# A change to a kernel

A Trainium2 kernel in Tile. Each change is traced through the code before it is run; then its result is given, and at the end why.

## The inputs

From the reference program:

~~~python
D_MODEL = 1024
BATCH = 1
SEQ = 256
DEPTH = 2
CHUNK = 64
N_A_LAYERS = DEPTH // 2
N_B_LAYERS = DEPTH - N_A_LAYERS
EPS = 1e-6
MA_HEADS = 8
MA_QK = 64
MA_V = D_MODEL // MA_HEADS
MA_CONV = 4
MA_QK_COLS = 2 * MA_HEADS * MA_QK
MA_PROJ = MA_QK_COLS + 2 * D_MODEL + 2 * MA_HEADS
SB_HEADS = 16
SB_DIM = D_MODEL // SB_HEADS
SB_BLOCK = 128
PEER_HEADS = 8
PEER_NKEYS = 128
PEER_EXPERTS = PEER_NKEYS * PEER_NKEYS
PEER_QDIM = 256
PEER_TOPK = 16
PEER_BLOCK = 128
PLE_DIM = 256
N_MIXERS = 2
D_FF = 2816
FFN_HALF = 0.5
MLA_HEADS = 16
MLA_Q_RANK = 512
MLA_KV_RANK = 256
MLA_NOPE = 64
MLA_ROPE = 32
MLA_V = 64
ROPE_THETA = 10000.0
FOX_HEADS = 16
FOX_HEAD_DIM = 64
Q_BLOCK = 128
N_MLA_LAYERS = (DEPTH + N_MIXERS - 1) // N_MIXERS
N_FOX_LAYERS = DEPTH // N_MIXERS
_drawn_inputs = setup_inputs
def setup_inputs(seed=0):
    out = dict(first_inputs(seed))
    for name, value in second_inputs(seed + 1).items():
        if name != "x":
            out[name + "_2"] = value
    return out
def setup_inputs(seed=0):
    import zlib
    import numpy as np
    out = dict(_drawn_inputs(seed))
    spreads = {}
    factors = {'ada_b': 3.315,
     'norm_mix_g': 6.409,
     'norm_ffn_g': 4.495,
     'ma_hnorm_g': 7.991,
     'kv_ada_b': 8.0,
     'kv_norm_g': 8.0,
     'k_norm_g': 8.0,
     'sb_q_norm_g': 8.0,
     'mla_g_q_lat_2': 3.612,
     'mla_g_qn_2': 3.76,
     'mla_g_kn_2': 3.477,
     'fox_g_qn_2': 3.949,
     'fox_g_kn_2': 3.056,
     'g_ple_2': 5.648}
    for name, (base, spread) in spreads.items():
        noise = np.random.default_rng([zlib.crc32(name.encode()), seed]).standard_normal(out[name].shape)
        drawn = base * np.exp(spread * noise) if base else spread * noise
        out[name] = __import__('jax').numpy.asarray(drawn.astype(out[name].dtype))
    for name, factor in factors.items():
        out[name] = (out[name] * factor).astype(out[name].dtype)
    return out
~~~

## The kernel

This version passes the check below. Parts that the changes do not touch are left out, as marked.

~~~python
import itertools as it
import math
from contextlib import ExitStack
import numpy as np
import concourse.bass as bass
import concourse.tile as tile
from concourse import mybir
F32 = mybir.dt.float32
F32R = mybir.dt.float32r
F16 = mybir.dt.float16
BF16 = mybir.dt.bfloat16
I32 = mybir.dt.int32
U32 = mybir.dt.uint32
AF = mybir.ActivationFunctionType
OP = mybir.AluOpType
AX = mybir.AxisListType
P = 128
S = 256
D = 1024
NK = D // P
EPS = 1e-6
BIG = 1e30
GROUPS = (44, 44, 40)
GSC = 16384.0
TB = 8
FFC = 22
TWO_PI_A = 6.28125
TWO_PI_B = 1.9350051879882812e-03
TWO_PI_C = 3.0198303e-07
MAGIC = 12582912.0
COLS = {}
ROWS = {}
def _col(name, n):
    COLS[name] = (sum(w for _, w in COLS.values()), n)
def _row(name, n):
    ROWS[name] = (sum(w for _, w in ROWS.values()), n)
# ... lines 37 to 58 left out
NCOL = sum(w for _, w in COLS.values())
# ... lines 60 to 62 left out
NROW = sum(w for _, w in ROWS.values())
C_ID, C_ONE, C_TRIU, C_NTRIL, C_MN, C_MT, C_MTS, C_IOTA, C_SEL = 0, 128, 256, 384, 512, 640, 768, 896, 1024
NCONST = 1024 + 8 * 128
# ... lines 66 to 79 left out
class Kern:
    def __init__(self, ctx, tc, I, out):
        self.tc, self.nc, self.I, self.out = tc, tc.nc, I, out
        nc = self.nc
        self.cpool = ctx.enter_context(tc.tile_pool(name="cpool", bufs=1))
        self.xpool = ctx.enter_context(tc.tile_pool(name="xpool", bufs=1))
        self.tpool = ctx.enter_context(tc.tile_pool(name="tpool", bufs=1))
        self.wpool = ctx.enter_context(tc.tile_pool(name="wpool", bufs=1))
        self.spool = ctx.enter_context(tc.tile_pool(name="spool", bufs=2))
        self.psum = ctx.enter_context(tc.tile_pool(name="psum", bufs=4, space=bass.MemoryType.PSUM))
        self.uid = 0
        self.consts = self.cpool.tile([P, 512 + 384], F32, name="consts")
# ... lines 92 to 96 left out
        self.cb = self.cpool.tile([P, 4, P], BF16, name="cb")
        self.iota = self.cpool.tile([P, P], F16, name="iota")
        self.cols = self.cpool.tile([P, NCOL], F32, name="cols")
        self.rows = self.cpool.tile([P, NROW], F32, name="rows")
        self.eps = self.cpool.tile([P, 1], F32, name="eps")
# ... lines 102 to 106 left out
        io = self.spool.tile([P, P], F32, name="io", tag="io", bufs=1)
# ... lines 108 to 111 left out
        self.identb, self.mN, self.mT, self.mTS = (self.cb[:, i, :] for i in range(4))
    def col(self, name, i=0, n=None):
        o, w = COLS[name]
        n = w - i if n is None else n
        return self.cols[:, o + i:o + i + n]
    def row(self, name):
        o, w = ROWS[name]
        return self.rows[:, o:o + w]
    def ps(self, tag="mm"):
        self.uid += 1
        t = self.psum.tile([P, 512], F32, tag=tag, name=f"ps_{tag}_{self.uid}")
        return t
    def small(self, n, tag, dt=F32):
        self.uid += 1
        return self.spool.tile([P, n], dt, tag=tag, name=f"{tag}_{self.uid}")
    def units(self, src, u):
        nc = self.nc
        L = src.shape[1]
        per = max(1, 2048 // u)
        o = 0
        while o < L:
            n = min(per * u, L - o)
            self.uid += 1
            raw = self.wpool.tile([P, 2048], F32, tag="raw", bufs=3, name=f"raw_{self.uid}")
# ... lines 136 to 139 left out
    def split(self, raw):
        nc = self.nc
        u = raw.shape[1]
        self.uid += 1
        hi = self.wpool.tile([P, 1024], F32R, tag="whi", bufs=3, name=f"whi_{self.uid}")
        lo = self.wpool.tile([P, 1024], F32R, tag="wlo", bufs=3, name=f"wlo_{self.uid}")
        nc.scalar.copy(hi[:, 0:u], raw)
        nc.vector.tensor_sub(lo[:, 0:u], raw, hi[:, 0:u])
        return hi[:, 0:u], lo[:, 0:u]
    def lin_m(self, xT, nk, srcs, ncol, evac):
        nc = self.nc
        xh, xl = xT
        kk = min(nk, 2)
        for nb, src in enumerate(srcs):
            pt = [self.ps("acc"), self.ps("acc")]
            k = 0
            for hi, lo in self.units(src, kk * ncol):
                for i in range(kk):
                    wh, wl = hi[:, i * ncol:(i + 1) * ncol], lo[:, i * ncol:(i + 1) * ncol]
                    for tb in range(2):
                        t = slice(tb * P, tb * P + P)
                        o = pt[tb][:, 0:ncol]
                        nc.tensor.matmul(o, xh[:, k, t], wh, start=(k == 0), stop=False)
                        nc.tensor.matmul(o, xh[:, k, t], wl, start=False, stop=False)
                        nc.tensor.matmul(o, xl[:, k, t], wh, start=False, stop=(k == nk - 1))
                    k += 1
            for tb in range(2):
                evac(nb, tb, pt[tb][:, 0:ncol])
    def lin_s(self, xT, hi, lo, m, o):
        nc = self.nc
        xh, xl = xT
        for k in range(NK):
            wh, wl = hi[:, k * m:(k + 1) * m], lo[:, k * m:(k + 1) * m]
            nc.tensor.matmul(o, wh, xh[:, k, :], start=(k == 0), stop=False)
            nc.tensor.matmul(o, wh, xl[:, k, :], start=False, stop=False)
            nc.tensor.matmul(o, wl, xh[:, k, :], start=False, stop=(k == NK - 1))
    def xT_tiles(self, nk):
        self.uid += 1
        hi = self.tpool.tile([P, NK, S], F32R, tag="xhi", bufs=1, name=f"xhi_{self.uid}")
        lo = self.tpool.tile([P, NK, S], F32R, tag="xlo", bufs=1, name=f"xlo_{self.uid}")
        return hi, lo
    def transpose_split(self, nat, nk, gain=None, shift=None):
        nc = self.nc
        hi, lo = self.xT_tiles(nk)
        for c0 in range(0, nk, 2):
# ... lines 185 to 199 left out
            else:
                self.uid += 1
                tmp = self.spool.tile([P, 512], F32, tag="tsp", name=f"tsp_{self.uid}")
# ... lines 203 to 208 left out
    def rstd(self, ss, out, n):
        nc = self.nc
        w = ss.shape[1]
        self.uid += 1
        sd = self.spool.tile([P, 16], F32, tag="sd", name=f"sd_{self.uid}")
        nc.scalar.activation(sd[:, 0:w], ss, AF.Sqrt, bias=self.eps, scale=1.0 / n)
        nc.vector.reciprocal(out, sd[:, 0:w])
    def normed(self, x, n):
# ... lines 217 to 219 left out
        buf = self.wpool.tile([P, 2048], F32, tag="raw", bufs=3, name=f"xn_{self.uid}")
# ... lines 221 to 228 left out
    def norm_T(self, gain, shift=None):
        xn = self.normed(self.x, D)
        return self.transpose_split(lambda tb, c: xn[tb][:, c * P:(c + 1) * P], NK, gain, shift)
    def residual(self, gate):
        nc = self.nc
        def evac(nb, tb, ps):
            xs = self.x[tb][:, nb * 512:(nb + 1) * 512]
            if isinstance(gate, float):
                nc.vector.scalar_tensor_tensor(xs, ps, gate, xs, OP.mult, OP.add)
            elif gate is None:
                nc.vector.tensor_add(xs, ps, xs)
            else:
                self.uid += 1
                t = self.spool.tile([P, 512], F32, tag="tsp", name=f"tsp_{self.uid}")
                nc.vector.tensor_mul(t, ps, gate[:, nb * 512:(nb + 1) * 512])
                nc.vector.tensor_add(xs, xs, t)
        return evac
    def ada_acc(self, src, cs):
        nc = self.nc
        self.uid += 1
        acc = self.wpool.tile([P, D], F32, tag="ada", bufs=1, name=f"ada_{self.uid}")
        for k0 in range(0, NK, 2):
            self.uid += 1
            raw = self.wpool.tile([P, 2048], F32, tag="raw", bufs=3, name=f"raw_{self.uid}")
            nc.sync.dma_start(raw.rearrange("p (k n) -> p k n", k=2),
                              src[k0 * P:(k0 + 2) * P, :].rearrange("(k p) n -> p k n", p=P))
            for i in range(2):
                k = k0 + i
                r = raw[:, i * D:(i + 1) * D]
                if k == 0:
                    nc.vector.tensor_scalar(acc, r, cs[:, 0:1], None, OP.mult)
                else:
                    nc.vector.scalar_tensor_tensor(acc, r, cs[:, k:k + 1], acc, OP.mult, OP.add)
        return acc
    def ada_col(self, src, bias, out):
        nc = self.nc
        acc = self.ada_acc(src, self.cs)
        ps = self.ps()
        for c in range(NK):
            nc.tensor.matmul(ps[:, c:c + 1], acc[:, c * P:(c + 1) * P], self.ones[:, 0:1], start=True, stop=True)
        nc.vector.tensor_add(out, ps[:, 0:NK], bias)
    def ada_scale(self, src, bias, g, out):
        nc = self.nc
        sc = self.small(NK, "adas")
        self.ada_col(src, bias, sc)
        nc.vector.scalar_tensor_tensor(out, sc, 1.0, g, OP.add, OP.mult)
    def ada_bcast(self, src, brow, out):
        nc = self.nc
        acc = self.ada_acc(src, self.cs)
        self.uid += 1
        for h in range(2):
            self.uid += 1
            hs = slice(h * 512, (h + 1) * 512)
            br = self.spool.tile([P, 512], F32, tag="tsp", name=f"adab_{self.uid}")
            nc.scalar.dma_start(br[0:1, :], brow[:, hs])
            nc.vector.tensor_add(acc[0:1, hs], acc[0:1, hs], br[0:1, :])
            ps = self.ps()
            nc.tensor.matmul(ps, self.ones, acc[:, h * 512:(h + 1) * 512], start=True, stop=True)
            nc.scalar.copy(out[:, h * 512:(h + 1) * 512], ps)
    def ada_layer(self, l):
        nc = self.nc
        w = self.I["ada_w"]
        b = self.I["ada_b"]
        m = self.mod[l]
        def src(e):
            return w[l, :, e * D:(e + 1) * D]
        def cb(e):
            return self.col(f"ada_b{l}", e * 8, 8)
        def brow(e):
            return b[l:l + 1, e * D:(e + 1) * D]
        yield self.ada_col(src(0), cb(0), m["sh1"])
        yield self.ada_scale(src(1), cb(1), self.col(f"norm_mix_g{l}"), m["a1"])
        yield self.ada_bcast(src(2), brow(2), m["g1"])
        yield self.ada_col(src(3), cb(3), m["sh2"])
        yield self.ada_scale(src(4), cb(4), self.col(f"norm_ffn_g{l}"), m["a2"])
        yield self.ada_bcast(src(5), brow(5), m["g2"])
    def log_sigmoid(self, out, x, pool, w, n):
        nc = self.nc
        a = pool.tile([w, n], F32, name=f"lsa_{self.uid}")
        e = pool.tile([w, n], F32, name=f"lse_{self.uid}")
        self.uid += 1
        nc.scalar.activation(a, x, AF.Abs)
        nc.scalar.activation(e, a, AF.Exp, scale=-1.0)
        nc.scalar.activation(a, e, AF.Ln, bias=1.0)
        nc.vector.scalar_tensor_tensor(out, x, 0.0, a, OP.min, OP.subtract)
    def cumsum(self, out, x, pool, w):
        nc = self.nc
        one = pool.tile([w, S], F32, name=f"one_{self.uid}")
        self.uid += 1
        nc.gpsimd.memset(one, 1.0)
        nc.vector.tensor_tensor_scan(out, one, x, 0.0, OP.mult, OP.add)
    def mlstm(self, ada):
        nc, I = self.nc, self.I
        m = self.mod[0]
        with self.tc.tile_pool(name="ml", bufs=1) as pl, self.tc.tile_pool(name="ml2", bufs=2) as p2:
            self.sel = pl.tile([8, 8, P], F32, name="sel")
            nc.scalar.dma_start(self.sel, I["consts"][0:8, C_SEL:C_SEL + 1024].rearrange("a (b c) -> a b c", b=8))
            hg = pl.tile([P, D], F32, name="hg")
            nc.scalar.dma_start(hg, I["hnorm_g"].to_broadcast([P, D]))
            kTz = pl.tile([P, 8, S], F32, name="kTz")
            nc.gpsimd.memset(kTz, 0.0)
            qT = pl.tile([P, 4, S], F32, name="qT")
            va = [pl.tile([P, 8, 130], F32, name=f"va{i}") for i in range(2)]
            og = [pl.tile([P, D], F32, name=f"og{i}") for i in range(2)]
            raw = [pl.tile([P, 8, 130], F32, name=f"rawn{i}") for i in range(2)]
            for i in range(2):
                nc.gpsimd.memset(va[i][:, :, 128:129], 1.0)
            xT = self.norm_T(m["a1"], m["sh1"])
            gw = pl.tile([P, NK * 64], F32, name="gw")
            nc.sync.dma_start(gw, I["ma_gate"])
# ... lines 339 to 341 left out
            iT = pl.tile([8, S], F32, name="iT")
            fT = pl.tile([8, S], F32, name="fT")
            B = pl.tile([8, S], F32, name="B")
            u = pl.tile([8, S], F32, name="u")
            M = pl.tile([8, S], F32, name="M")
            en = pl.tile([8, S], F32, name="en")
# ... lines 348 to 356 left out
            nat = pl.tile([P, 2, 2, 8], F32, name="nat")
# ... lines 358 to 363 left out
            for c in range(8):
# ... lines 365 to 367 left out
                buf = p2.tile([P, S + 3], F32, name="cbuf")
                nc.gpsimd.memset(buf[:, 0:3], 0.0)
                nc.scalar.copy(buf[:, 3:S + 3], ps[:, 0:S])
                y = p2.tile([P, S], F32, name="cy")
                cw = self.col("conv", c * 4, 4)
                nc.vector.tensor_scalar(y, buf[:, 0:S], cw[:, 0:1], None, OP.mult)
                for j in range(1, 4):
                    nc.vector.scalar_tensor_tensor(y, buf[:, j:j + S], cw[:, j:j + 1], y, OP.mult, OP.add)
                if c < 4:
                    nc.scalar.activation(qT[:, c, :], y, AF.Silu)
                else:
                    for h in range(2):
                        r = slice(h * 64, h * 64 + 64)
                        nc.scalar.activation(kTz[r, 2 * (c - 4) + h, :], y[r], AF.Silu)
            def ev_v(nb, tb, ps):
                nc.scalar.copy(va[tb][:, 4 * nb:4 * nb + 4, 0:128], ps.rearrange("p (a b) -> p a b", a=4))
            self.lin_m(xT, NK, [I["ma_vo"][i] for i in range(2)], 512, ev_v)
            for h in range(8):
# ... lines 386 to 391 left out
                E = p2.tile([P, 384], F32, name="E")
                nc.scalar.activation(E[:, 0:S], pm[:, 0:S], AF.Exp, bias=nat[:, 0, 0, h:h + 1], scale=-1.0)
                nc.scalar.activation(E[:, S:384], pm[:, S:384], AF.Exp, bias=nat[:, 0, 1, h:h + 1], scale=-1.0)
                pz = self.ps()
                nc.tensor.matmul(pz[:, 0:S], kTz[:, h, 0:P], qT[:, h // 2, :], start=True, stop=True)
                nc.tensor.matmul(pz[:, S:384], kTz[:, h, P:S], qT[:, h // 2, P:S], start=True, stop=True)
                Z = p2.tile([P, 384], F32, name="Z")
                nc.vector.scalar_tensor_tensor(Z, pz[:, 0:384], 0.125, E, OP.mult, OP.mult)
                pn = self.ps("acc")
                nc.tensor.matmul(pn[:, 0:129], Z[:, 0:P], va[0][:, h, 0:129], start=True, stop=True)
                nc.tensor.matmul(pn[:, 256:385], Z[:, P:S], va[0][:, h, 0:129], start=True, stop=False)
# ... lines 403 to 405 left out
            for _ in range(3):
                next(ada)
            def ev_o(nb, tb, ps):
                o = og[tb][:, nb * 512:(nb + 1) * 512]
                nc.scalar.activation(o, ps, AF.Sigmoid)
                nc.vector.tensor_mul(o, o, hg[:, nb * 512:(nb + 1) * 512])
            self.lin_m(xT, NK, [I["ma_vo"][2 + i] for i in range(2)], 512, ev_o)
            for tb in range(2):
# ... lines 414 to 419 left out
                sq = p2.tile([P, D], F32, name=f"sq{tb}", bufs=1)
# ... lines 421 to 428 left out
            yT = self.transpose_split(lambda tb, c: og[tb][:, c * P:(c + 1) * P], NK)
            self.lin_m(yT, NK, [I["ma_w_out"][i] for i in range(2)], 512, self.residual(m["g1"]))
    def head_rstd(self, src, H, dh, ss, tag="xn"):
        nc = self.nc
        self.uid += 1
        sq = self.hpool.tile([P, 1536], F32, tag="hsq", name=f"hsq_{self.uid}")
        s3 = sq[:, 0:H * dh].rearrange("p (h d) -> p h d", h=H)
        nc.scalar.activation(s3, src, AF.Square)
        nc.vector.tensor_reduce(ss, s3, AX.X, OP.add)
    def pv(self, po, h, v, a0, a1):
        nc = self.nc
        o = po[(h % 2) * 64:(h % 2) * 64 + 64]
        vs = slice(h * 64, h * 64 + 64)
        nc.tensor.matmul(o[:, 0:S], v[0][:, vs], a0, start=True, stop=False, skip_group_check=True)
        nc.tensor.matmul(o[:, P:S], v[1][:, vs], a1, start=False, stop=True, skip_group_check=True)
    def pv_out(self, po, yT, p):
        nc = self.nc
        nc.scalar.copy(yT[0][:, p, :], po[:, 0:S])
        nc.vector.tensor_sub(yT[1][:, p, :], po[:, 0:S], yT[0][:, p, :])
    def stick(self, ada):
        nc, I = self.nc, self.I
        m = self.mod[1]
        with self.tc.tile_pool(name="sk", bufs=1) as pl, self.tc.tile_pool(name="sk2", bufs=2) as p2, \
                self.tc.tile_pool(name="sk3", bufs=2) as self.hpool:
            kTz = pl.tile([P, 16, S], F32, name="kTz")
            nc.gpsimd.memset(kTz, 0.0)
            qT = pl.tile([P, 8, S], F32, name="qT")
            qk = [pl.tile([P, D], F32, name=f"qk{i}") for i in range(2)]
            v = [pl.tile([P, D], F32, name=f"v{i}") for i in range(2)]
            kg, qg = self.col("k_norm_g"), self.small(1, "qg")
            nc.vector.tensor_scalar(qg, self.col("sb_q_norm_g"), 0.125, None, OP.mult)
            def ev_qk(nb, tb, ps):
                p3 = ps.rearrange("p (a b) -> p a b", a=8)
                ss = self.small(16, "ss")
                self.head_rstd(p3, 8, 64, ss[:, 0:8])
                self.rstd(ss[:, 0:8], ss[:, 8:16], 64)
                o = qk[tb][:, nb * 512:(nb + 1) * 512].rearrange("p (a b) -> p a b", a=8)
                nc.vector.tensor_mul(o, p3, ss[:, 8:16][:, :, None].to_broadcast([P, 8, 64]))
            def ev_v(nb, tb, ps):
                nc.scalar.copy(v[tb][:, nb * 512:(nb + 1) * 512], ps)
            xn = self.normed(self.x, D)
            hk = self.transpose_split(lambda tb, c: xn[tb][:, c * P:(c + 1) * P], NK, self.kva, self.kvs)
            self.lin_m(hk, NK, [I["kv_w"][i] for i in range(2)], 512, ev_qk)
            for p in range(8):
# ... lines 473 to 477 left out
            self.lin_m(hk, NK, [I["kv_w"][2 + i] for i in range(2)], 512, ev_v)
            hq = self.transpose_split(lambda tb, c: xn[tb][:, c * P:(c + 1) * P], NK, m["a1"], m["sh1"])
            self.lin_m(hq, NK, [I["sb_w_q"][i] for i in range(2)], 512, ev_qk)
            for p in range(0, 8, 2):
# ... lines 482 to 487 left out
            next(ada)
            yT = self.xT_tiles(8)
            for p in range(8):
                z0, z1 = self.ps("acc"), self.ps("acc")
                for i in range(2):
                    h = 2 * p + i
# ... lines 494 to 499 left out
                for z, n, nm in ((z0, 512, "0"), (z1, 256, "1")):
                    a = p2.tile([P, n], F32, name="sa" + nm)
                    s_ = p2.tile([P, n], F32, name="ss" + nm)
                    nc.scalar.activation(a, z[:, 0:n], AF.Abs)
                    nc.scalar.activation(a, a, AF.Exp, scale=-1.0)
                    nc.scalar.activation(a, a, AF.Ln, bias=1.0)
                    nc.vector.scalar_tensor_tensor(s_, z[:, 0:n], 0.0, a, OP.max, OP.add)
                    sp.append(s_)
# ... lines 508 to 514 left out
                a0 = p2.tile([P, 512], F32, name="a0")
                a1 = p2.tile([P, 256], F32, name="a1")
                nc.scalar.activation(a0, z0, AF.Exp)
                nc.scalar.activation(a1, z1[:, 0:S], AF.Exp)
                po = self.ps()
                for i in range(2):
                    self.pv(po, 2 * p + i, v, a0[:, i * S:(i + 1) * S], a1[:, i * P:(i + 1) * P])
                self.pv_out(po, yT, p)
            next(ada)
            next(ada)
            self.lin_m(yT, NK, [I["sb_w_out"][i] for i in range(2)], 512, self.residual(m["g1"]))
    def attend(self, qT, kT, v, p2, yT):
        nc = self.nc
        for p in range(8):
            s0, s1 = self.ps("acc"), self.ps("acc")
            for i in range(2):
                h = 2 * p + i
                o0, o1 = s0[:, i * P:(i + 1) * P], s1[:, i * S:(i + 1) * S]
                nc.tensor.matmul(o0, qT[:, h, 0:P], kT[:, h, 0:P], start=True, stop=False, skip_group_check=True)
                nc.tensor.matmul(o0, self.identb, self.mN, start=False, stop=True, skip_group_check=True)
                nc.tensor.matmul(o1, qT[:, h, P:S], kT[:, h, :], start=True, stop=False, skip_group_check=True)
                nc.tensor.matmul(o1[:, P:S], self.identb, self.mN, start=False, stop=True, skip_group_check=True)
            st = self.small(12, "smx")
            nc.vector.tensor_reduce(st[:, 0:2], s0[:, 0:S].rearrange("p (a b) -> p a b", a=2), AX.X, OP.max, negate=True)
            nc.vector.tensor_reduce(st[:, 2:4], s1.rearrange("p (a b) -> p a b", a=2), AX.X, OP.max, negate=True)
            e0 = p2.tile([P, 2, P], F32, name="e0")
            e1 = p2.tile([P, 2, S], F32, name="e1")
            for i in range(2):
                nc.scalar.activation(e0[:, i, :], s0[:, i * P:(i + 1) * P], AF.Exp, bias=st[:, i:i + 1],
                                     accum_out=st[:, 4 + i:5 + i])
                nc.scalar.activation(e1[:, i, :], s1[:, i * S:(i + 1) * S], AF.Exp, bias=st[:, 2 + i:3 + i],
                                     accum_out=st[:, 6 + i:7 + i])
            nc.vector.reciprocal(st[:, 8:12], st[:, 4:8])
            for i in range(2):
                nc.vector.tensor_scalar(e0[:, i, :], e0[:, i, :], st[:, 8 + i:9 + i], None, OP.mult)
                nc.vector.tensor_scalar(e1[:, i, :], e1[:, i, :], st[:, 10 + i:11 + i], None, OP.mult)
            t0, t1 = self.ps(), self.ps()
            for i in range(2):
                nc.tensor.transpose(t0[:, i * S:i * S + P], e0[:, i, :], self.ident)
                nc.tensor.transpose(t0[:, i * S + P:(i + 1) * S], e1[:, i, 0:P], self.ident)
                nc.tensor.transpose(t1[:, i * P:(i + 1) * P], e1[:, i, P:S], self.ident)
            a0 = p2.tile([P, 512], F32, name="a0")
            a1 = p2.tile([P, 256], F32, name="a1")
            nc.scalar.copy(a0, t0)
            nc.vector.tensor_copy(a1, t1[:, 0:S])
            po = self.ps()
            for i in range(2):
                self.pv(po, 2 * p + i, v, a0[:, i * S:(i + 1) * S], a1[:, i * P:(i + 1) * P])
            self.pv_out(po, yT, p)
# ... lines 564 to 576 left out
    def mla(self):
        nc, I = self.nc, self.I
        with self.tc.tile_pool(name="mla", bufs=1) as pl, self.tc.tile_pool(name="mla2", bufs=2) as p2, \
                self.tc.tile_pool(name="mla3", bufs=1) as self.hpool:
# ... lines 581 to 583 left out
            for tb in range(2):
                pi = pl.tile([P, 1], I32, name=f"posi{tb}")
                pf = pl.tile([P, 1], F32, name=f"posf{tb}")
                nc.scalar.dma_start(pi, I["positions"][tb * P:(tb + 1) * P, :])
                nc.vector.tensor_copy(pf, pi)
                ang = pl.tile([P, 16], F32, name=f"ang{tb}")
                nc.vector.tensor_scalar(ang, self.row("inv_freq"), pf, None, OP.mult)
                sc = []
                for i, off in enumerate((0.0, math.pi / 2)):
                    kq = pl.tile([P, 16], F32, name=f"kq{tb}{i}")
                    r = pl.tile([P, 16], F32, name=f"sc{tb}{i}")
# ... lines 595 to 604 left out
                for w in ("q", "k"):
                    t4 = pl.tile([P, 4, 16], F32, name=f"t4{w}{tb}")
# ... lines 607 to 611 left out
            lat = [pl.tile([P, 768 + 32], F32, name=f"lat{i}") for i in range(2)]
            def ev_a(nb, tb, ps):
                nc.scalar.copy(lat[tb][:, 0:512], ps)
            def ev_b(nb, tb, ps):
                nc.scalar.copy(lat[tb][:, 512:800], ps)
# ... lines 617 to 620 left out
            q = [pl.tile([P, 16, 96], F32, name=f"q{i}") for i in range(2)]
            k = [pl.tile([P, 16, 96], F32, name=f"k{i}") for i in range(2)]
            v = [pl.tile([P, D], F32, name=f"v{i}") for i in range(2)]
            def ev_q(nb, tb, ps):
                nc.scalar.copy(q[tb].rearrange("p a b -> p (a b)")[:, nb * 512:(nb + 1) * 512], ps)
# ... lines 626 to 628 left out
            def ev_kv(nb, tb, ps):
                if nb < 2:
                    nc.scalar.copy(k[tb][:, nb * 8:(nb + 1) * 8, 0:64], ps.rearrange("p (a b) -> p a b", a=8))
                else:
                    nc.scalar.copy(v[tb][:, (nb - 2) * 512:(nb - 1) * 512], ps)
            self.lin_m(ckvT, 2, [I["mla_ukv"][i] for i in range(4)], 512, ev_kv)
            def rope(o1, o2, x1, x2, t4, H, nm):
                shp = [P, H, 16]
                def b(j):
                    return t4[:, j:j + 1, :].to_broadcast(shp)
                ta = p2.tile([P, H, 16], F32, name="ra" + nm)
                tb_ = p2.tile([P, H, 16], F32, name="rb" + nm)
                tc_ = p2.tile([P, H, 16], F32, name="rc" + nm)
# ... lines 642 to 647 left out
            for tb in range(2):
# ... lines 649 to 652 left out
                pe = p2.tile([P, 16, 32], F32, name="pe")
                rope(pe[:, :, 0:16], pe[:, :, 16:32], q[tb][:, :, 64:80], q[tb][:, :, 80:96], tab["q", tb], 16, "q")
                nc.scalar.copy(q[tb][:, :, 64:96], pe)
            qT = pl.tile([96, 16, S], F32, name="qT")
            self.heads96_T(q, qg, qT)
            for tb in range(2):
# ... lines 659 to 668 left out
                pe1 = p2.tile([P, 1, 32], F32, name="pe1")
# ... lines 670 to 672 left out
            kT = pl.tile([96, 16, S], F32, name="kT")
# ... lines 674 to 677 left out
    def fox(self):
        nc, I = self.nc, self.I
        with self.tc.tile_pool(name="fx", bufs=1) as pl, self.tc.tile_pool(name="fx2", bufs=2) as p2, \
                self.tc.tile_pool(name="fx3", bufs=2) as self.hpool:
# ... lines 682 to 685 left out
            q = [pl.tile([P, 16, 96], F32, name=f"q{i}") for i in range(2)]
            k = [pl.tile([P, 16, 96], F32, name=f"k{i}") for i in range(2)]
            v = [pl.tile([P, D], F32, name=f"v{i}") for i in range(2)]
# ... lines 689 to 693 left out
            fw = pl.tile([P, NK * 16], F32, name="fw")
# ... lines 695 to 698 left out
            fT = pl.tile([16, S], F32, name="fT")
            cT = pl.tile([16, S], F32, name="cT")
# ... lines 701 to 708 left out
            def ev(dst):
                def f(nb, tb, ps):
                    p3 = ps.rearrange("p (a b) -> p a b", a=8)
                    ss = self.small(16, "ss")
                    self.head_rstd(p3, 8, 64, ss[:, 0:8])
                    self.rstd(ss[:, 0:8], ss[:, 8:16], 64)
                    nc.vector.tensor_mul(dst[tb][:, nb * 8:(nb + 1) * 8, 0:64], p3,
                                         ss[:, 8:16][:, :, None].to_broadcast([P, 8, 64]))
                return f
            def ev_v(nb, tb, ps):
                nc.scalar.copy(v[tb][:, nb * 512:(nb + 1) * 512], ps)
            qT = pl.tile([96, 16, S], F32, name="qT")
            kT = pl.tile([96, 16, S], F32, name="kT")
# ... lines 722 to 729 left out
    def ffn(self, src, gain):
        nc = self.nc
        with self.tc.tile_pool(name="ff", bufs=2) as p2:
            hT = self.norm_T(gain)
            acc = [self.ps("acc") for _ in range(4)]
            def second(c, st):
                ah, al, wh, wl = st
                for tb in range(2):
                    t = slice(tb * P, tb * P + P)
                    for nh in range(2):
                        n = slice(nh * 512, nh * 512 + 512)
                        o = acc[tb * 2 + nh]
                        nc.tensor.matmul(o, ah[:, t], wh[:, n], start=(c == 0), stop=False)
                        nc.tensor.matmul(o, ah[:, t], wl[:, n], start=False, stop=False)
                        nc.tensor.matmul(o, al[:, t], wh[:, n], start=False, stop=(c == FFC - 1))
            prev = None
            for c in range(FFC):
# ... lines 747 to 752 left out
                sg = p2.tile([P, S], F32, name="sg")
                ac = p2.tile([P, S], F32, name="ac")
                ah = p2.tile([P, S], F32R, name="ah")
                al = p2.tile([P, S], F32R, name="al")
# ... lines 757 to 766 left out
    def ple(self, l):
        nc, I = self.nc, self.I
        with self.tc.tile_pool(name="pe", bufs=1) as pl:
            hT = self.norm_T(self.col(f"g_ple_{l}"))
            ga = [pl.tile([P, D], F32, name=f"ga{i}") for i in range(2)]
            pr = pl.tile([P, 2, S], F32, name="pr")
            ph = pl.tile([P, 2, S], F32R, name="ph")
            pw = pl.tile([P, 2, S], F32R, name="pw")
# ... lines 775 to 777 left out
            def ev_g(nb, tb, ps):
                nc.scalar.activation(ga[tb][:, nb * 512:(nb + 1) * 512], ps, AF.Sigmoid)
            def ev_p(nb, tb, ps):
                g = ga[tb][:, nb * 512:(nb + 1) * 512]
                xs = self.x[tb][:, nb * 512:(nb + 1) * 512]
                nc.vector.tensor_mul(g, ps, g)
                nc.vector.tensor_add(xs, xs, g)
            self.lin_m(hT, NK, [I["ple_gate"][l, i] for i in range(2)], 512, ev_g)
            self.lin_m((ph, pw), 2, [I["ple_proj"][l, i] for i in range(2)], 512, ev_p)
    def peer(self, l, extra=None):
        nc, I = self.nc, self.I
        m = self.mod[l]
        NG = len(GROUPS)
        J0 = [sum(GROUPS[:g]) for g in range(NG)]
        with ExitStack() as ctx:
            pool = ctx.enter_context(self.tc.tile_pool(name="pr", bufs=1))
            idx = {}
            for nm in ("iT", "jT", "gh", "gl"):
                idx[nm] = pool.tile([P, S], F16, name=f"{nm}_{l}")
            X = {}
            hT = self.norm_T(m["a2"], m["sh2"])
            rctx = ctx.enter_context(ExitStack())
            rp = rctx.enter_context(self.tc.tile_pool(name="rt", bufs=1))
            s_sb = [rp.tile([P, 16, P], F32, name=f"s_sb{i}_{l}") for i in range(2)]
            keys = rp.tile([P, 2, P], F32, name=f"keys_{l}")
            nc.scalar.dma_start(keys, I["peer_keys"][l])
            for c0 in range(0, 16, 4):
                pss = [self.ps("acc"), self.ps("acc")]
                for c in range(c0, c0 + 4):
# ... lines 807 to 809 left out
                    qs = rp.tile([P, S], F32, tag="qs", bufs=2, name=f"qs_{l}_{c}")
# ... lines 811 to 814 left out
                for tb in range(2):
                    nc.scalar.copy(s_sb[tb][:, c0:c0 + 4, :], pss[tb].rearrange("p (a b) -> p a b", a=4))
            def route():
                for tb in range(2):
                    yield from self.route(l, tb, s_sb[tb], rp, idx)
            def u_phase(g):
                X[g] = (pool2 if g % 2 else pool).tile([P, max(GROUPS), S], F32, tag="X", name=f"X{g}_{l}")
                for j0 in range(0, GROUPS[g], 2):
                    ps = self.ps()
                    for i, (hi, lo) in enumerate(self.units(I["peer_u"][l, (J0[g] + j0) // 2], 1024)):
                        self.lin_s(hT, hi, lo, P, ps[:, i * S:(i + 1) * S])
                    nc.scalar.activation(X[g][:, j0:j0 + 2, :].rearrange("p a b -> p (a b)"), ps, AF.Gelu)
                    yield
            def g_phase(g):
                gs = GROUPS[g]
                NQ = TB // 4
                for t0 in range(0, S, TB):
                    self.uid += 1
                    A = pool.tile([P, NQ, P, 4], F16, tag="A", bufs=2, name=f"A_{self.uid}")
                    E = pool.tile([P, NQ, max(GROUPS), 4], F16, tag="E", bufs=2, name=f"E_{self.uid}")
                    B = pool.tile([P, 2, NQ, max(GROUPS), 4], F16, tag="B", bufs=2, name=f"B_{self.uid}")
                    def tok(nm, n):
                        return idx[nm][:, t0:t0 + TB].rearrange("p (q t) -> p q t", t=4)[:, :, None, :].to_broadcast(
                            [P, NQ, n, 4])
                    nc.vector.tensor_tensor(A, self.iota4[:, None, :, :].to_broadcast([P, NQ, P, 4]), tok("iT", P),
                                            OP.is_equal)
                    io = self.iota4[:, None, J0[g]:J0[g] + gs, :].to_broadcast([P, NQ, gs, 4])
                    nc.vector.tensor_tensor(E[:, :, 0:gs, :], io, tok("jT", gs), OP.is_equal)
                    for s in range(2):
                        nc.vector.tensor_mul(B[:, s, :, 0:gs, :], E[:, :, 0:gs, :], tok(("gh", "gl")[s], gs))
                    ps = self.ps()
                    for i in range(TB):
                        o = ps[:, i * gs:(i + 1) * gs]
                        for s in range(2):
                            nc.tensor.matmul(o, A[:, i // 4, :, i % 4], B[:, s, i // 4, 0:gs, i % 4], start=(s == 0),
                                             stop=(s == 1))
                    xs = X[g][:, 0:gs, t0:t0 + TB]
                    nc.vector.scalar_tensor_tensor(xs, ps[:, 0:TB * gs].rearrange("p (t j) -> p j t", t=TB), 1.0 / GSC, xs,
                                                   OP.mult, OP.mult)
                    yield
            acc = []
            def v_phase(g):
                if g == 0:
                    acc.extend(self.ps("acc") for _ in range(4))
                gs = GROUPS[g]
                for j0 in range(0, gs, 2):
                    self.uid += 1
                    wh = pool.tile([P, 2, S], F32R, tag="wh", bufs=2, name=f"wh_{self.uid}")
                    wl = pool.tile([P, 2, S], F32R, tag="wl", bufs=2, name=f"wl_{self.uid}")
                    xs = X[g][:, j0:j0 + 2, :]
                    nc.scalar.copy(wh, xs)
                    nc.vector.tensor_sub(wl, xs, wh)
                    for i, (hi, lo) in enumerate(self.units(I["peer_v"][l, (J0[g] + j0) // 2], 1024)):
                        first, last = (g == 0 and j0 + i == 0), (g == NG - 1 and j0 + i == gs - 1)
                        for tb in range(2):
                            t = slice(tb * P, tb * P + P)
                            for nh in range(2):
                                n = slice(nh * 512, nh * 512 + 512)
                                o = acc[tb * 2 + nh]
                                nc.tensor.matmul(o, wh[:, i, t], hi[:, n], start=first, stop=False)
                                nc.tensor.matmul(o, wh[:, i, t], lo[:, n], start=False, stop=False)
                                nc.tensor.matmul(o, wl[:, i, t], hi[:, n], start=False, stop=last)
                    yield
            def par(a, b, na, nb_):
                ia = ib = 0
                while ia < na or ib < nb_:
                    if ib * na <= ia * nb_ and ib < nb_:
                        if next(b, 0) == 0:
                            pass
                        ib += 1
                    else:
                        next(a, 0)
                        ia += 1
                for _ in a:
                    pass
                for _ in b:
                    pass
            NB = S // TB
            none = iter(())
            par(u_phase(0), route(), GROUPS[0] // 2, 36)
            rctx.close()
            pool2 = ctx.enter_context(self.tc.tile_pool(name="pr2", bufs=1))
            for g in range(1, NG + 1):
                if g < NG:
                    par(u_phase(g), g_phase(0) if g == 1 else none, GROUPS[g] // 2, NB)
                ex = g_phase(g) if g < NG else (extra if extra is not None else none)
                par(v_phase(g - 1), ex, GROUPS[g - 1] // 2, NB if g < NG else 8)
            ev = self.residual(m["g2"])
            for tb in range(2):
                for nh in range(2):
                    ev(nh, tb, acc[tb * 2 + nh])
    def route(self, l, tb, s, rp, idx):
        nc = self.nc
        H = 8
        def t(shape, nm, dt=F32):
            self.uid += 1
            return rp.tile(shape, dt, tag="r_" + nm, name=f"r_{nm}_{self.uid}")
        def top16(src, tmp, v, ix):
            nc.vector.max(v[:, 0:8], src)
            nc.vector.match_replace(tmp, v[:, 0:8], src, -3e38)
            nc.vector.max(v[:, 8:16], tmp)
            nc.vector.max_index(ix[:, 0:8], v[:, 0:8], src)
            nc.vector.max_index(ix[:, 8:16], v[:, 8:16], tmp)
        tv = t([P, 16, 16], "tv")
        ti = t([P, 16, 16], "ti", U32)
        for c in range(16):
            tmp = t([P, 256], "tmp")
            top16(s[:, c, :], tmp[:, 0:P], tv[:, c, :], ti[:, c, :])
            if c % 2:
                yield
        tif = t([P, 16, 16], "tif")
        nc.vector.tensor_copy(tif, ti)
# ... lines 927 to 946 left out
        for side in range(2):
# ... lines 948 to 964 left out
            res.append(sel)
            yield
        ts = slice(tb * P, (tb + 1) * P)
        ps = self.ps()
# ... lines 969 to 973 left out
        nc.scalar.copy(idx["jT"][:, ts], ps[:, 2 * P:3 * P])
        yield
    def run(self, stop=99):
        nc, I = self.nc, self.I
        self.x = [self.xpool.tile([P, D], F32, name=f"x{i}") for i in range(2)]
        for tb in range(2):
            nc.scalar.dma_start(self.x[tb], I["x"][tb * P:(tb + 1) * P, :])
        self.nones = self.cpool.tile([P, P], F32, name="nones")
        nc.gpsimd.memset(self.nones, -1.0)
        self.iota32 = self.cpool.tile([P, P], F32, name="iota32")
        nc.vector.tensor_copy(self.iota32, self.iota)
        self.iota4 = self.cpool.tile([P, P, 4], F16, name="iota4")
        nc.vector.tensor_copy(self.iota4, self.iota[:, :, None].to_broadcast([P, P, 4]))
        self.cs = self.cpool.tile([P, NK], F32, name="cs")
        nc.scalar.activation(self.cs, self.col("c"), AF.Silu)
        self.mod = []
        gt = {nm: self.cpool.tile([P, D], F32, name=f"{nm}b") for nm in ("g1", "g2")}
        for l in range(2):
            d = {nm: self.cpool.tile([P, NK], F32, name=f"{nm}_{l}") for nm in ("sh1", "a1", "sh2", "a2")}
            d.update(gt)
            self.mod.append(d)
        self.kva = self.cpool.tile([P, NK], F32, name="kva")
        self.kvs = self.cpool.tile([P, NK], F32, name="kvs")
        a0, a1 = self.ada_layer(0), self.ada_layer(1)
        for _ in range(2):
            next(a0)
        def late():
            w = I["kv_ada_w"]
            yield from a0
            yield from it.islice(a1, 2)
            yield self.ada_col(w[:, 0:D], self.col("kv_ada_b", 0, 8), self.kvs)
            yield self.ada_scale(w[:, D:2 * D], self.col("kv_ada_b", 8, 8), self.col("kv_norm_g"), self.kva)
        def rest():
            yield from a1
        stages = [
            lambda: self.mlstm(a0),
            lambda: self.peer(0, late()),
            lambda: self.stick(a1),
            lambda: self.peer(1, a1),
            lambda: self.ffn(I["ffn1"][0], self.col("g_ffn1_0")),
            lambda: self.mla(),
            lambda: self.ffn(I["ffn2"][0], self.col("g_ffn2_0")),
            lambda: self.ple(0),
            lambda: self.ffn(I["ffn1"][1], self.col("g_ffn1_1")),
            lambda: self.fox(),
            lambda: self.ffn(I["ffn2"][1], self.col("g_ffn2_1")),
            lambda: self.ple(1),
        ]
        if self.first:
            [None for _ in a0]
            [None for _ in late()]
            if self.first > 2:
                next(a1)
# ... lines 1027 to 1032 left out
def _m(w, nb=512):
    k, n = w.shape
    return w.reshape(k // P, P, n // nb, nb).transpose(2, 1, 0, 3).reshape(n // nb, P, (k // P) * nb)
def _s(w):
    n = w.shape[1]
    return w.reshape(NK, P, n // P, P).transpose(2, 1, 0, 3).reshape(n // P, P, NK * P)
def _cols(v):
    return v.reshape(-1, P).T
def layout(inputs):
    g = {k: np.asarray(v) for k, v in inputs.items()}
    A = {}
# ... lines 1044 to 1062 left out
    for nm in ("ffn1", "ffn2"):
        L = []
# ... lines 1065 to 1085 left out
    def put(name, a, r=0):
        o, n = COLS[name]
        cols[r:r + a.shape[0], o:o + n] = a
# ... lines 1089 to 1115 left out
    def putr(name, a):
        o, n = ROWS[name]
        rows[0, o:o + n] = a.reshape(-1)
# ... lines 1119 to 1124 left out
def build(tc, I, out, stop=99, first=0):
    with ExitStack() as ctx:
        k = Kern(ctx, tc, I, out)
        k.first = first
        k.run(stop)
def kernel(**inputs):
# ... lines 1131 to 1134 left out
    for name, a in layout(inputs).items():
        arrays[f"in_{name}_dram"] = a
        aps[name] = nc.dram_tensor(f"in_{name}_dram", a.shape, mybir.dt.from_np(a.dtype), kind="ExternalInput").ap()
    out = nc.dram_tensor("out_0_dram", (S, D), F32, kind="ExternalOutput").ap()
# ... lines 1139 to 1143 left out
~~~

## The check

Each version is built for the chip and then run in the instruction-level simulator with its race detector on. The run must end, and the outputs must be finite and agree with the reference within bounds. A version can fail by a data race, a semaphore race, a deadlock, NaN or inf, wrong values, a read of memory that it has not written, or a refusal by the build. The simulator fills memory that was never written with NaN and refuses most reads of bytes that still belong to an earlier tile. Tile gives a tile its slot at its first write; tiles of one tag take their slots in the order in which the code first writes them, while other ready work may be reordered; a deadlock over slots is found when the kernel is built. The race detector takes semaphore waits and drains, with what follows from them, as order. Queue order serves between TensorE's matmuls and transposes, except in the row-tile case below; on another engine it does not order a compute instruction's write after an earlier compute instruction's read, whatever the distance. It also counts as data races, when nothing orders them, two engines on one PSUM bank and 32-partition quadrant, reads included; two matmuls from different row tiles of one tiling mode into one bank and quadrant; and two Pool instructions in which different Q7 cores both read or both write the same 16 partitions, the cores being counted from each operand's start partition. A wait on an engine's compute instruction covers its earlier compute instructions. Most reads of SBUF or PSUM bytes last written under another tensor's name are refused, padding included.

## Change 1, to the kernel above

~~~diff
--- before.py
+++ after.py
@@ -259,10 +259,15 @@
                     nc.vector.tensor_scalar(acc, r, cs[:, 0:1], None, OP.mult)
                 else:
                     nc.vector.scalar_tensor_tensor(acc, r, cs[:, k:k + 1], acc, OP.mult, OP.add)
+            if k0 < NK - 2:
+                yield
         return acc
     def ada_col(self, src, bias, out):
-        nc = self.nc
-        acc = self.ada_acc(src, self.cs)
+        yield from self.ada_sum(src, bias, out)
+        yield
+    def ada_sum(self, src, bias, out):
+        nc = self.nc
+        acc = yield from self.ada_acc(src, self.cs)
         ps = self.ps()
         for c in range(NK):
             nc.tensor.matmul(ps[:, c:c + 1], acc[:, c * P:(c + 1) * P], self.ones[:, 0:1], start=True, stop=True)
@@ -270,11 +275,12 @@
     def ada_scale(self, src, bias, g, out):
         nc = self.nc
         sc = self.small(NK, "adas")
-        self.ada_col(src, bias, sc)
+        yield from self.ada_sum(src, bias, sc)
         nc.vector.scalar_tensor_tensor(out, sc, 1.0, g, OP.add, OP.mult)
+        yield
     def ada_bcast(self, src, brow, out):
         nc = self.nc
-        acc = self.ada_acc(src, self.cs)
+        acc = yield from self.ada_acc(src, self.cs)
         self.uid += 1
         for h in range(2):
             self.uid += 1
@@ -285,6 +291,7 @@
             ps = self.ps()
             nc.tensor.matmul(ps, self.ones, acc[:, h * 512:(h + 1) * 512], start=True, stop=True)
             nc.scalar.copy(out[:, h * 512:(h + 1) * 512], ps)
+        yield
     def ada_layer(self, l):
         nc = self.nc
         w = self.I["ada_w"]
@@ -296,12 +303,16 @@
             return self.col(f"ada_b{l}", e * 8, 8)
         def brow(e):
             return b[l:l + 1, e * D:(e + 1) * D]
-        yield self.ada_col(src(0), cb(0), m["sh1"])
-        yield self.ada_scale(src(1), cb(1), self.col(f"norm_mix_g{l}"), m["a1"])
-        yield self.ada_bcast(src(2), brow(2), m["g1"])
-        yield self.ada_col(src(3), cb(3), m["sh2"])
-        yield self.ada_scale(src(4), cb(4), self.col(f"norm_ffn_g{l}"), m["a2"])
-        yield self.ada_bcast(src(5), brow(5), m["g2"])
+        yield from self.ada_col(src(0), cb(0), m["sh1"])
+        yield from self.ada_scale(src(1), cb(1), self.col(f"norm_mix_g{l}"), m["a1"])
+        yield from self.ada_bcast(src(2), brow(2), m["g1"])
+        yield from self.ada_col(src(3), cb(3), m["sh2"])
+        yield from self.ada_scale(src(4), cb(4), self.col(f"norm_ffn_g{l}"), m["a2"])
+        yield from self.ada_bcast(src(5), brow(5), m["g2"])
+    @staticmethod
+    def blocks(gen, n):
+        for _ in range(4 * n):
+            next(gen, None)
     def log_sigmoid(self, out, x, pool, w, n):
         nc = self.nc
         a = pool.tile([w, n], F32, name=f"lsa_{self.uid}")
@@ -403,8 +414,7 @@
                 nc.tensor.matmul(pn[:, 256:385], Z[:, S:384], va[1][:, h, 0:129], start=False, stop=True)
                 for tb in range(2):
                     nc.scalar.copy(raw[tb][:, h, 0:129], pn[:, tb * 256:tb * 256 + 129])
-            for _ in range(3):
-                next(ada)
+            self.blocks(ada, 3)
             def ev_o(nb, tb, ps):
                 o = og[tb][:, nb * 512:(nb + 1) * 512]
                 nc.scalar.activation(o, ps, AF.Sigmoid)
@@ -485,7 +495,7 @@
                         nc.tensor.transpose(ps[:, i * S + tb * P:i * S + (tb + 1) * P],
                                             qk[tb][:, (p + i) * P:(p + i + 1) * P], self.ident)
                 nc.scalar.activation(qT[:, p:p + 2, :].rearrange("p a b -> p (a b)"), ps, AF.Copy, scale=qg)
-            next(ada)
+            self.blocks(ada, 1)
             yT = self.xT_tiles(8)
             for p in range(8):
                 z0, z1 = self.ps("acc"), self.ps("acc")
@@ -520,8 +530,7 @@
                 for i in range(2):
                     self.pv(po, 2 * p + i, v, a0[:, i * S:(i + 1) * S], a1[:, i * P:(i + 1) * P])
                 self.pv_out(po, yT, p)
-            next(ada)
-            next(ada)
+            self.blocks(ada, 2)
             self.lin_m(yT, NK, [I["sb_w_out"][i] for i in range(2)], 512, self.residual(m["g1"]))
     def attend(self, qT, kT, v, p2, yT):
         nc = self.nc
@@ -875,30 +884,35 @@
                                 nc.tensor.matmul(o, wh[:, i, t], lo[:, n], start=False, stop=False)
                                 nc.tensor.matmul(o, wl[:, i, t], hi[:, n], start=False, stop=last)
                     yield
-            def par(a, b, na, nb_):
-                ia = ib = 0
-                while ia < na or ib < nb_:
-                    if ib * na <= ia * nb_ and ib < nb_:
-                        if next(b, 0) == 0:
-                            pass
+            def par(a, na, b, nb_):
+                ib = 0
+                for ia in range(na):
+                    while ib * na <= ia * nb_ and ib < nb_:
+                        next(b, None)
                         ib += 1
-                    else:
-                        next(a, 0)
-                        ia += 1
+                    next(a, None)
+                for _ in range(nb_ - ib):
+                    next(b, None)
                 for _ in a:
-                    pass
-                for _ in b:
                     pass
             NB = S // TB
             none = iter(())
-            par(u_phase(0), route(), GROUPS[0] // 2, 36)
+            if extra is None:
+                extra = none
+            par(u_phase(0), GROUPS[0] // 2, route(), 40)
             rctx.close()
             pool2 = ctx.enter_context(self.tc.tile_pool(name="pr2", bufs=1))
             for g in range(1, NG + 1):
+                if g == 1:
+                    par(u_phase(g), GROUPS[g] // 2, g_phase(0), NB)
+                elif g < NG:
+                    par(u_phase(g), GROUPS[g] // 2, extra, 12)
                 if g < NG:
-                    par(u_phase(g), g_phase(0) if g == 1 else none, GROUPS[g] // 2, NB)
-                ex = g_phase(g) if g < NG else (extra if extra is not None else none)
-                par(v_phase(g - 1), ex, GROUPS[g - 1] // 2, NB if g < NG else 8)
+                    par(v_phase(g - 1), GROUPS[g - 1] // 2, g_phase(g), NB)
+                else:
+                    par(v_phase(g - 1), GROUPS[g - 1] // 2, extra, 8)
+            for _ in extra:
+                pass
             ev = self.residual(m["g2"])
             for tb in range(2):
                 for nh in range(2):
@@ -995,14 +1009,13 @@
         self.kva = self.cpool.tile([P, NK], F32, name="kva")
         self.kvs = self.cpool.tile([P, NK], F32, name="kvs")
         a0, a1 = self.ada_layer(0), self.ada_layer(1)
-        for _ in range(2):
-            next(a0)
+        self.blocks(a0, 2)
         def late():
             w = I["kv_ada_w"]
             yield from a0
-            yield from it.islice(a1, 2)
-            yield self.ada_col(w[:, 0:D], self.col("kv_ada_b", 0, 8), self.kvs)
-            yield self.ada_scale(w[:, D:2 * D], self.col("kv_ada_b", 8, 8), self.col("kv_norm_g"), self.kva)
+            yield from it.islice(a1, 8)
+            yield from self.ada_col(w[:, 0:D], self.col("kv_ada_b", 0, 8), self.kvs)
+            yield from self.ada_scale(w[:, D:2 * D], self.col("kv_ada_b", 8, 8), self.col("kv_norm_g"), self.kva)
         def rest():
             yield from a1
         stages = [
@@ -1023,7 +1036,7 @@
             [None for _ in a0]
             [None for _ in late()]
             if self.first > 2:
-                next(a1)
+                self.blocks(a1, 1)
             stages = stages[self.first:]
         for s in stages[:stop]:
             s()
~~~

### Trace

1. The hunks in order.
 - `ada_acc` becomes a generator that yields after k0 = 0, 2, 4. It touches tag `ada` (wpool, bufs=1) and tag `raw` (bufs=3).
 - `ada_col` wraps a new `ada_sum` and adds a final yield. It uses one `mm` PSUM tile.
 - `ada_scale` and `ada_bcast` delegate with `yield from` and end with a yield. Tags are `adas`, `tsp`, `mm`.
 - `ada_layer` uses `yield from`, and the new `blocks` calls `next` 4n times.
 - `mlstm` and `stick` replace their `next` calls by `blocks`.
 - `par` takes a new argument order and no longer drains `b`. The route budget goes from 36 to 40.
 - The g loop gives `extra` 12 trips beside `u_phase(2)` and 8 beside `v_phase(2)`, then drains it.
 - `run` uses `blocks(a0, 2)`, `islice(a1, 8)` and `yield from`.

2. How many `next` calls does one ada block take? With NK = 8, k0 runs 0, 2, 4, 6. Call 1 does k = 0, 1 and yields, call 2 does k = 2, 3, and call 3 does k = 4, 5. Call 4 does k = 6, 7, returns acc, runs the matmuls and the write of `out`, and stops at the block's own yield. That is four calls, with the result already emitted in the fourth. `ada_scale` goes through `ada_sum`, not `ada_col`, so it gains no extra yield: its fourth call also does `scalar_tensor_tensor(out, sc, 1.0, g, ...)`. `ada_bcast` finishes both halves in its fourth. The factor 4 in `blocks` matches all three kinds.

3. Is every modulation value written before its first reader in program order? In `run`, `blocks(a0, 2)` makes 8 calls, giving layer 0's `sh1` and `a1`, which `mlstm` reads in `norm_T`. `mlstm` then makes 12 calls: `g1` (read by its residual), `sh2`, `a2` (read by `peer(0)`). Layer 0's `g2` remains, 4 calls.

4. `late()` holds a0's 4 calls, 8 from a1 (layer 1 `sh1`, `a1`), 4 for `kvs` and 4 for `kva`, in total 20. `islice(a1, 8)` stops after its eighth item without taking a ninth and does not close a1. In `peer(0)` the budgets are 12 at g = 2 and 8 at g = 3, again 20. The first four calls write `g2`, well ahead of `self.residual(m["g2"])`, and `for _ in extra` takes any remainder before that read. `kva`, `kvs`, `a1`, `sh1` of layer 1 are complete before `stick`.

5. In `stick`, `blocks(ada, 1)` writes layer 1's `g1` and `blocks(ada, 2)` writes `sh2`, `a2`. The tile `g1` is shared through `gt`; mlstm's residual reads came earlier in code order, so Tile's tracked write-after-read dependency covers the rewrite. `peer(1, a1)` has 4 calls left for `g2`, consumed within the first 12 at g = 2. Peer 0's residual read the old `g2` already. No overwrite precedes a needed read.

6. Can acc of tag `ada`, one slot, now live across other work and deadlock? acc gets its slot at the k = 0 write and keeps it over three yields. The only other requester is another `ada_acc`. Blocks within `late` are sequential, and no place advances a0 and a1 in turn within a block: every handover falls at a multiple of four. So one acc is live at a time, and its last read (matmul, or the two halves of `ada_bcast`) does not depend on a later acc.

7. Tag `raw`, three slots: each ada step writes one raw, uses it in the two k passes and leaves it. The neighbour `u_phase` yields only after its `for ... self.units` loop has finished, and `v_phase` likewise, so no half-used raw is suspended. The tiles named `xn_` also use tag `raw`; in `peer` they are consumed by `norm_T` before the phases. In `stick`, `blocks(ada, 1)` stands where `next(ada)` stood and requests the same four raws after the last `xn` read by `hq`. No raw is held across that waits for a later raw.

8. PSUM: during `par(u_phase(2), ..., extra, 12)` the four `acc` banks hold open sums from `v_phase(0)`, the first with start=True in group 0. Ada uses `self.ps()`, tag `mm`, another four banks, so the one-column matmuls with start=True clear bits only in an `mm` bank. The Trainium skill's PSUM page says the zero region is that bank and the written quadrants. The open sums keep their bits. Each `mm` tile is read by VectorE or ScalarE under Tile's dependencies, as are those of `u_phase`, and is released without need of a later one.

9. `sc = self.small(NK, "adas")` is called before the yields but takes its slot at its first write, in call 4. Two slots, one live. `tsp` tiles in `ada_bcast` are born and read within one call. `self.uid` rises at each tile name, so interleaving repeats none.

10. `par` by hand for `u_phase(1)`, na = 22, nb = 32: at ia = 0, ib = 0 passes and ib = 1 fails (22 <= 0 is false), then a runs. At ia = 11, ib continues while ib*22 <= 352, so up to ib = 17. At ia = 21, 672/22 = 30.5, so ib = 31; the tail loop runs the last one. Thus 32 calls of `g_phase`, whose body comes before each of its 32 yields: all tokens done. `v_phase(0)` then reads a full X[0]. For X[2], na = 20 and `u_phase(2)` is drained, then `g_phase(2)` makes 32 calls before `v_phase(2)`. X[2] in `pool` takes X[0]'s slot after `v_phase(0)`, as its code order permits.

11. Does `route()` fit 40 calls, now that `b` is not drained? The printed yields per tb are 8 (odd c), 2 (sides) and 1 final, 11 in all. Lines 927 to 946 and 948 to 964 are left out. One yield per head there would give 19 per tb, 38 in total. More than 20 per tb would leave the last `idx` writes unissued. The printed lines show 22 against 40 and no overrun.

12. Legality: no new engine operand, shape or pool appears; the matmuls, DMAs and copies are the former ones reordered. `none` is defined before `extra = none`, and an empty iterator is safe in `next(b, None)`. Space does not grow.

13. Forecast: the riskiest new access is acc held across interleaved phases, closed by the four-call block boundaries and the separate `mm` tag. The remaining doubt is the undrained route of step 11, which no printed line turns into a failure. A pass is expected.

Verdict before the run: it passes the check (chance of passing: 88 in 100).

### Result

The version passed the check.

## Why change 1 passed

A near version deadlocked:

~~~text
DeadlockException: Deadlock detected!
Tile qg_2853_29581 (needed by I-29582, InstMemset from kernel.py::686) is waiting for a slot of tag 'qg' of pool 'spool' (bufs=2); all of that tag's slots are held by qg_1080_11255, qg_2313_24196.
Tile ada_983_10409 (needed by I-10412, InstTensorScalarPtr from kernel.py::259) is waiting for a slot of tag 'ada' of pool 'wpool' (bufs=1); all of that tag's slots are held by ada_802_8396.
Tile raw_1008_10616 (needed by I-10617, InstDMACopy from kernel.py::136) is waiting for a slot of tag 'raw' of pool 'wpool' (bufs=3); all of that tag's slots are held by raw_1006_10608, raw_984_10410, raw_997_10528.
[cut]
~~~

From that version to this one:

~~~diff
--- before.py
+++ after.py
@@ -260,7 +260,11 @@
                 else:
                     nc.vector.scalar_tensor_tensor(acc, r, cs[:, k:k + 1], acc, OP.mult, OP.add)
-            yield
+            if k0 < NK - 2:
+                yield
         return acc
     def ada_col(self, src, bias, out):
+        yield from self.ada_sum(src, bias, out)
+        yield
+    def ada_sum(self, src, bias, out):
         nc = self.nc
         acc = yield from self.ada_acc(src, self.cs)
@@ -272,6 +276,7 @@
         nc = self.nc
         sc = self.small(NK, "adas")
-        yield from self.ada_col(src, bias, sc)
+        yield from self.ada_sum(src, bias, sc)
         nc.vector.scalar_tensor_tensor(out, sc, 1.0, g, OP.add, OP.mult)
+        yield
     def ada_bcast(self, src, brow, out):
         nc = self.nc
@@ -287,4 +292,5 @@
             nc.tensor.matmul(ps, self.ones, acc[:, h * 512:(h + 1) * 512], start=True, stop=True)
             nc.scalar.copy(out[:, h * 512:(h + 1) * 512], ps)
+        yield
     def ada_layer(self, l):
         nc = self.nc
~~~

The riskiest place is the handover between generators. Tag `ada` has one slot, and the matmuls that read an `acc` write an `mm` tile, whose tag also takes its slots in code order, so here an `acc` must have been read before a different generator starts its own. In this version the yields after k0 = 0, 2, 4 and the block-end yield make four calls. The fourth emits the k = 6, 7 sums, the matmuls and the write of `out`. The handovers at `blocks(...)` and `it.islice(a1, 8)` therefore leave no `acc` pending.

The near version also yielded after k0 = 6, before `return acc`, and had no block-end yield. Its eighth item from a1 left an `acc` whose matmuls would be traced only when `stick` resumed a1. `late()` then started the `kvs` block, whose first write needs the same slot. The slot waits for matmuls that come later in the code. The message shows this: `ada_983_10409`, needed by an `InstTensorScalarPtr` (the k == 0 multiply), waits while `ada_802_8396` holds the only slot. Likely 802 is a1's second block and 983 the `kvs` block; the message does not name them so. `raw_984_10410` is likely held behind that write, and the `qg` wait is likely downstream.

The rule, slots taken at first write in code order, comes from the stated Tile rule and the message. Tile found this while building, so no program existed.

On a chip. No chip run of this version is shown, and a pass in the simulator leaves that open.

The trace in hindsight. The forecast was right. Step 2 with step 6 decided it: four calls finish a block, and every handover (8, 12, 4, 8, 4, 8) is a multiple of four. 

Step 11 rested on left-out route lines. Its printed count, 8 + 2 + 1 = 11 yields per tb and 22 in all, is right, while 38 was a supposition. The pass settles that the undrained route with 40 calls gives acceptable results in the simulator; it does not reveal the real yield count.

Step 3 matters for the near version too: after its first eight calls, layer 0's `a1` would still be unwritten when `norm_T` reads it (not run; the deadlock is what was reported).

To carry over. When straight-line work becomes a generator advanced by fixed counts, check that each counted stop falls after the last read of any single-slot tile and the write of the result, above all where another generator using the same tag takes over.
